# A change to a kernel

A Trainium2 kernel in Tile for eight cores. Each change is traced through the code before it is run; then its result is given, and at the end why.

## The inputs

From the reference program:

~~~python
D_MODEL = 2048
BATCH = 1
SEQ = 256
DEPTH = 2
CHUNK = 64
Q_BLOCK = 128
N_A = DEPTH // 2
N_B = DEPTH - N_A
RWKV_HEAD = 64
RWKV_HEADS = D_MODEL // RWKV_HEAD
DECAY_LORA = max(32, int(round(1.8 * D_MODEL ** 0.5 / 32)) * 32)
AAA_LORA = max(32, int(round(1.8 * D_MODEL ** 0.5 / 32)) * 32)
GN_EPS = 64e-5
DIFF_HEADS = D_MODEL // 256
DIFF_HEAD_DIM = D_MODEL // DIFF_HEADS // 2
SUBLN_EPS = 1e-5
DEEPNORM_ALPHA = (2.0 * DEPTH) ** 0.25
DEEPNORM_BETA = (8.0 * DEPTH) ** -0.25
LN_EPS = 1e-5
DEPTH_2 = 1
N_META = 16
POOL_WIDTH = D_MODEL // 2
POOL_WINDOWS = (2, 4, 8, 16)
N_POOL_GROUPS = len(POOL_WINDOWS)
POOL_GROUP_DIM = POOL_WIDTH // N_POOL_GROUPS
CONV_WIDTH = D_MODEL // 2
CONV_KERNEL = 31
D_FF = 4 * D_MODEL
IN_COLS = POOL_WIDTH + 2 * CONV_WIDTH + 2 * D_MODEL
RMS_EPS = 1e-6
_drawn_inputs = setup_float32
def setup_float32(seed=0):
    out = dict(first_inputs(seed))
    for name, value in second_inputs(seed + 1).items():
        if name != "x":
            out[name + "_2"] = value
    return out
def setup_float32(seed=0):
    import zlib
    import numpy as np
    out = dict(_drawn_inputs(seed))
    spreads = {}
    factors = {'a_mu_lora': 5.28,
     'a_w1': 8.0,
     'a_w2': 8.0,
     'a_k_k': 7.893,
     'a_k_a': 5.662,
     'a_gn_g': 5.921,
     'a_gn_b': 22.965,
     'b_lambda': 8.0,
     'b_subln_g': 7.82,
     'ln_b': 3.906,
     'b_dw_2': 3.358,
     'conv_ln_b_2': 6.52}
    for name, (base, spread) in spreads.items():
        noise = np.random.default_rng([zlib.crc32(name.encode()), seed]).standard_normal(out[name].shape)
        drawn = base * np.exp(spread * noise) if base else spread * noise
        out[name] = __import__('jax').numpy.asarray(drawn.astype(out[name].dtype))
    for name, factor in factors.items():
        out[name] = (out[name] * factor).astype(out[name].dtype)
    return out
def setup_inputs():
    return {k: jnp.asarray(v).astype(jnp.bfloat16) for k, v in setup_float32(0).items()}
~~~

## The kernel

This version passes the check below. Parts that the changes do not touch are left out, as marked.

~~~python
import math
import ml_dtypes
import numpy as np
import concourse.bass as bass
from concourse import mybir
A = mybir.ActivationFunctionType
O = mybir.AluOpType
X = mybir.AxisListType.X
BF = mybir.dt.bfloat16
F32 = mybir.dt.float32
R8 = ("core_a", "core_b", "hbm")
G8 = [list(range(8))]
ALPHA = 4.0 ** 0.25
LAM0 = 0.8 - 0.6 * math.exp(-0.3)
KC = 38.8
EM = math.exp(-0.5)
def input_shard_spec():
    last = (None, None, R8)
    return {
        "a_w_in": (None, None, None, R8),
        "a_w0": (None, R8), "a_w2": last, "a_a0": (None, R8), "a_a2": last,
        "a_k_k": (None, R8), "a_k_a": (None, R8), "a_r_k": (None, R8, None),
        "a_gn_g": (None, R8), "a_gn_b": (None, R8), "a_w_out": (None, R8, None),
        "w_k_shared": (None, R8), "w_v_shared": (None, R8),
        "b_w_out": (None, R8, None), "w_pool_out_2": last, "w_dw_2": last, "b_dw_2": (None, R8),
        "w_conv_out_2": last, "conv_ln_g_2": (None, R8), "conv_ln_b_2": (None, R8), "w_o_2": (None, R8, None), "w_up_2": last,
        "w_down_2": (None, R8, None),
    }
# ... lines 29 to 65 left out
def kernel(tc, ins, outs):
    nc = tc.nc
    V, S, P, T, D = nc.vector, nc.scalar, nc.gpsimd, nc.tensor, nc.sync
# ... lines 69 to 72 left out
    HX = (0, 1)
    with tc.sbuf_pool(name="wp", bufs=1) as wp, tc.sbuf_pool(name="kp", bufs=1) as kp, \
# ... lines 75 to 78 left out
        NB = {}
        def ps(shape, dt=F32):
            return pp.tile(shape, dt, name="ps", tag="ps")
        NB = dict(xs=2, Mo0=2, Mo1=2, Mo2=2, RB=2, KA=2, RK=2, gat=2, sb=2, f=2, sga=2, dc=2, oy=2, m_=2, zf=2, aT=2,
                  xg=2, e_=2, gs2=2, os=2)
        def tmp(shape, dt=BF, tag=None, bufs=None):
            return cur["tp"].tile(shape, dt, name=tag, tag=tag, bufs=bufs or NB.get(tag, 1))
        def mm(out, l, r, a=True, z=True):
            return T.matmul(out, lhsT=l, rhs=r, start=a, stop=z)
        def pin(inst):
            tc.keep_in_program_order(inst)
        def fill(n, src):
            p_ = ps([128, src.shape[1]])
            for _ in range(n):
                pin(mm(p_[:], src[:, 0:128], src))
        def tt(e, out, a, b, op):
            return e.tensor_tensor(out=out, in0=a, in1=b, op=op)
        def ts(e, out, a, s1, op0, s2=None, op1=None):
            if op1 is None:
                e.tensor_scalar(out=out, in0=a, scalar1=s1, scalar2=None, op0=op0)
            else:
                e.tensor_scalar(out=out, in0=a, scalar1=s1, scalar2=s2, op0=op0, op1=op1)
        def act(out, in_, f, **k):
            return S.activation(out=out, in_=in_, func=f, **k)
        def kpv(ap):
            return ap.rearrange("(k p) c -> p k c", p=128)
        def pkv(ap):
            return ap.rearrange("(p k) c -> p k c", p=128)
        def wload(t, src, n, dim=1):
            st = t.shape[1] // n
            for i in range(n):
                D.dma_start(out=t[:, i * st:(i + 1) * st, :], in_=src[:, i * st:(i + 1) * st, :])
        for t in ("sgd", "sgc", "aa", "cs", "pex", "piv", "kk"):
            tmp([128, 2, 256], F32, t)
        xt = wp.tile([128, 2, 2048], BF, name="xt", tag="xt")
# ... lines 114 to 116 left out
        mk = kp.tile([128, 14, 128], BF, name="mk")
        md = masks_d[:, :].rearrange("p (m c) -> p m c", c=128)
        P.dma_start(out=mk[:, 0, :], in_=md[:, 0, :])
        (I_, MD, MO16, MO32, MO64, MDT, MS, MI, MIN, BLK, O2048, O1024, O256, HM) = [mk[:, i, :] for i in range(14)]
        MOFF = [MO16, MO32, MO64]
        mub = kp.tile([128, 6, 16], BF, name="mub")
        P.dma_start(out=mub[:, 4:6, :], in_=ins["a_mu_lora"][0].rearrange("s (p k) -> p s k", k=16))
        P.dma_start(out=mub[:, 0:4, :], in_=ins["a_mu_proj"][0].rearrange("s (p k) -> p s k", k=16))
        rows = kp.tile([128, 2, 128], BF, name="rows")
        V.memset(rows[:], 0.0)
        fill(14, rows[:].rearrange("p a c -> p (a c)"))
        rowe = kp.tile([16, 128], BF, name="rowe")
# ... lines 129 to 137 left out
        lora = wp.tile([128, 4, 16, 96], BF, name="lora", tag="lora")
# ... lines 139 to 141 left out
        xwb = wp.tile([128, 16384], BF, name="xw", tag="w32b")
# ... lines 143 to 145 left out
        xsb = wp.tile([128, 4, 16, 256], BF, name="xsb", tag="big")
# ... lines 147 to 151 left out
        w2 = wp.tile([96, 256], BF, name="w2")
        a2 = wp.tile([96, 256], BF, name="a2")
        w32a = wp.tile([128, 4, 16, 256], BF, name="w32a", tag="w32a")
        wload(w32a[:, 1], pkv(ins["a_w_in"][0][1]), 2)
        D.dma_start(out=w2[:], in_=ins["a_w2"][0])
        D.dma_start(out=a2[:], in_=ins["a_a2"][0])
        wload(w32a[:, 0], pkv(ins["a_w_in"][0][0]), 2)
        D.dma_start(out=mk[:, 1:, :], in_=md[:, 1:, :])
        for i in (2, 3):
            wload(w32a[:, i], pkv(ins["a_w_in"][0][i]), 2)
        gnb = tmp([128, 2, 256], BF, "gnb")
        D.dma_start(out=gnb[:, 0, :], in_=ins["a_gn_g"][:, :].to_broadcast([128, 256]))
        D.dma_start(out=gnb[:, 1, :], in_=ins["a_gn_b"][:, :].to_broadcast([128, 256]))
        bdr = kp.tile([1, 128], BF, name="bdr")
        D.dma_start(out=bdr[:], in_=ins["b_dw_2"][:, :])
        wo1 = wp.tile([128, 2, 2048], BF, name="wo1", tag="wo")
        wload(wo1, kpv(ins["a_w_out"][0]), 2)
        core = kp.tile([128, 640], F32, name="core")
        D.dma_start(out=core[:], in_=core_d[bass.ds(pid_s, 1), :, :].rearrange("o p c -> p (o c)"))
        full = {}
        fr = [0, 0]
        for k, sl, src, n in (("ln_g0", 0, ins["ln_g"][0], 16), ("ln_b0", 0, ins["ln_b"][0], 16),
                              ("ln_g1", 0, ins["ln_g"][1], 16), ("ln_b1", 0, ins["ln_b"][1], 16),
                              ("g_pre", 0, ins["g_pre_mix_2"][0], 16), ("g_post", 0, ins["g_post_mix_2"][0], 16),
                              ("g_pml", 0, ins["g_pre_mlp_2"][0], 16), ("g_pom", 0, ins["g_post_mlp_2"][0], 16),
                              ("dw", 1, ins["w_dw_2"][0].flatten(), 31), ("subln", 1, ins["b_subln_g"][0], 2), ("pscale", 1, ins["pool_scale_2"][0], 8),
                              ("lam", 1, ins["b_lambda"][0].flatten(), 4)):
            D.dma_start(out=rows[fr[sl]:fr[sl] + n, sl, :], in_=src.rearrange("(r c) -> r c", c=128))
            full[k] = (sl, fr[sl], n)
            fr[sl] += n
        wo2 = wp.tile([128, 2, 2048], BF, name="wo2", tag="lora")
        wload(wo2, kpv(ins["b_w_out"][0]), 2)
        wgp = wp.tile([128, 2, 8, 256], BF, name="wgp", tag="xt")
        wgr, wpo = wgp[:, 0], wgp[:, 1]
        D.dma_start(out=wgr, in_=ins["w_pool_grp_2"][0].rearrange("g c d -> (g c) d").rearrange("(k p) d -> p k d", p=128))
        D.dma_start(out=wpo, in_=kpv(ins["w_pool_out_2"][0]))
        cst = kp.tile([128, 6], F32, name="cst")
        for i, v in enumerate((1e-5, 64e-5, 1e-6, KC, -KC, 12.0 * math.log(2.0))):
            V.memset(cst[:, i:i + 1], v)
        EPS5, GNE, EPS6, CKC, CNKC, CLN = [cst[:, i:i + 1] for i in range(6)]
        ones32 = kp.tile([128, 128], F32, name="ones32")
        V.memset(ones32[:], 1.0)
        o2k32 = kp.tile([128, 128], F32, name="o2k32")
        V.memset(o2k32[:], 1.0 / 2048)
        muf = kp.tile([128, 6, 16], F32, name="muf")
        V.tensor_copy(muf[:], mub[:])
        for h in HX:
            for b in range(2):
                pt = ps([128, 8, 128], BF)
                for i in range(8):
                    k = b * 8 + i
                    T.transpose(pt[:, i, :], xt[:, h, k::16], I_)
                o = xT[:, b * 8:b * 8 + 8, 2 + 128 * h:130 + 128 * h]
                if b:
                    act(o, pt[:], A.Copy)
                else:
                    V.tensor_copy(o, pt[:])
        def own_c(k, j):
            return vE[:, own[k] + j:own[k] + j + 1]
        def sig(out, in_ap, shape, bias=None, tag="sgc"):
            c = tmp(shape, F32, tag)
            if bias is None:
                ts(V, c[:], in_ap, -40.0, O.max)
            else:
                for j in range(2):
                    ts(V, c[:, j], in_ap[j], bias[j], O.add, -40.0, O.max)
            act(c[:], c[:], A.Exp, scale=-1.0)
            act(c[:], c[:], A.Ln, bias=1.0)
            act(out, c[:], A.Exp, scale=-1.0)
        for i, w in enumerate((w1, a1)):
            tt(P, w1m[:, i], w, mub[:, 4 + i, :].unsqueeze(2).to_broadcast([128, 16, 96]), O.mult)
        x_ = xT[:, :, 2:258]
        for h in HX:
            hs = slice(128 * h, 128 * h + 128)
            tt(V, xx[:, :, hs], xT[:, :, 1 + 128 * h:129 + 128 * h], x_[:, :, hs], O.subtract)
        vE = kp.tile([128, 16], F32, name="vE")
        pt = ps([128, 16], BF)
        T.transpose(pt[:], rowe[:], mk[0:16, 0, 0:16])
        V.tensor_copy(vE[:], pt[:])
        um0 = kp.tile([128, 16, 16], BF, name="um0")
        def meta_prep():
            tt(V, mss[:, 0:1], mss[:, 0:1], mss[:, 1:2], O.add)
            act(mss[:, 0:1], mss[:, 0:1], A.Ln, scale=1.0 / 2048, bias=EPS6[0:16])
            act(mss[:, 0:1], mss[:, 0:1], A.Exp, scale=-0.5)
            ts(V, mt, mt, mss[:, 0:1], O.mult)
            pt = ps([128, 16, 16], BF)
            for k in range(16):
                i_ = T.transpose(pt[:, k, :], mt[:, k * 128:(k + 1) * 128], mk[0:16, 0, 0:16])
                if k == 0:
                    pin(i_)
            act(um0[:], pt[:], A.Copy)
        xs = {}
        def mix(i):
            m_ = xsb[:, i]
            for k in range(16):
                if i == 1 or i == 0 and k % 4:
                    ts(V, m_[:, k, :], xx[:, k, :], muf[:, i, k:k + 1], O.mult)
                else:
                    act(m_[:, k, :], xx[:, k, :], A.Copy, scale=muf[:, i, k:k + 1])
            for b in range(2):
                sl = slice(8 * b, 8 * b + 8)
                tt(P if i == 2 else V, m_[:, sl, :], m_[:, sl, :], x_[:, sl, :], O.add)
            return m_
        pl = [ps([96, 256]) for _ in range(2)]
        for i, w in enumerate((w1, a1)):
            for k in range(16):
                mm(pl[i][:], w[:, k, :], x_[:, k, :], k == 0, False)
            for k in range(16):
                mm(pl[i][:], w1m[:, i, k, :], xx[:, k, :], False, k == 15)
        xs[1] = mix(1)
        th = tmp([96, 256], F32, "ysq", 2)
        ts(V, th[:], pl[0][:], -20.0, O.max)
        act(th[:], th[:], A.Exp, scale=-2.0)
        act(th[:], th[:], A.Ln, bias=1.0)
        act(th[:], th[:], A.Exp, scale=-1.0)
        mss = tmp([16, 2], F32, "mss")
        junk = tmp([16, 1024], BF, "RB")
        for i in range(2):
            pin(act(junk[:], mt[:, i * 1024:(i + 1) * 1024], A.Square, accum_out=mss[:, i:i + 1]))
        thb = tmp([96, 2, 256], BF, "kr")
        ts(V, thb[:, 0, :], th[:], 2.0, O.mult, -1.0, O.add)
        V.tensor_copy(thb[:, 1, :], pl[1][:])
        pz = [[ps([128, 256]) for j in range(2)] for _ in range(2)]
        def lora2():
            for i, w in enumerate((w2, a2)):
                for j in range(2):
                    mm(pz[i][j][:], w[:, j * 128:(j + 1) * 128], thb[:, i, :])
        def projT(i, m_):
            pj = [ps([128, 256]) for j in range(2)]
            for j in range(2):
                if j and i == 1:
                    lora2()
                for k in range(16):
                    mm(pj[j][:], w32a[:, i, k, j * 128:(j + 1) * 128], m_[:, k, :], k == 0, k == 15)
            return pj
        pj = projT(1, xs[1])
        sg = tmp([128, 2, 256], F32, "sgd")
        sig(sg[:], [p[:] for p in pz[0]], [128, 2, 256], [own_c("a_w0", j) for j in range(2)])
        aa = tmp([128, 2, 256], F32, "aa")
        sig(aa[:], [p[:] for p in pz[1]], [128, 2, 256], [own_c("a_a0", j) for j in range(2)])
        cs = tmp([128, 2, 256], F32, "cs")
        for j in range(2):
            for h in HX:
                hs = slice(128 * h, 128 * h + 128)
                V.tensor_tensor_scan(out=cs[:, j, hs], data0=ones32[:], data1=sg[:, j, hs], initial=0.0, op0=O.mult, op1=O.add)
        tt(V, sg[:], cs[:], sg[:], O.subtract)
        pe = tmp([128, 2], F32, "pe")
        act(pe[:], cs[:, :, 127], A.Exp, scale=-EM)
        pex = tmp([128, 2, 256], F32, "pex")
        act(pex[:], sg[:], A.Exp, scale=-EM, bias=CKC)
        piv = tmp([128, 2, 256], F32, "piv")
        act(piv[:], cs[:], A.Exp, scale=EM, bias=CNKC)
        act(cs[:], cs[:], A.Exp, scale=-EM, bias=CKC)
        rkb = tmp([128, 2, 4], BF, "rkb")
        for j in range(2):
            ts(V, rkb[:, j, :], HM[:, 4 * j:4 * j + 4], own_c("a_r_k", j), O.mult)
        omka = tmp([128, 2], F32, "omka")
        ts(V, omka[:], vE[:, own["a_k_a"]:own["a_k_a"] + 2], -1.0, O.mult, 1.0, O.add)
        PL = tmp([128, 2, 128], F32, "PL")
        for j in range(2):
            ts(V, PL[:, j], BLK, pe[:, j:j + 1], O.mult)
        xs[0] = mix(0)
        kk = tmp([128, 2, 256], F32, "kk")
        kr = tmp([128, 2, 256], BF, "kr")
        for j in range(2):
            ts(V, kk[:, j], pj[j][:], own_c("a_k_k", j), O.mult)
            act(kr[:, j], pj[j][:], A.Copy)
        ksq = tmp([128, 2, 256], BF, "ksq")
        act(ksq[:], kk[:], A.Square)
        pjr = projT(0, xs[0])
        pn = ps([128, 2, 256])
        for j in range(2):
            mm(pn[:, j, :], BLK, ksq[:, j, :])
        rn = tmp([128, 2, 256], F32, "sgc")
        ts(V, rn[:], pn[:], 1e-24, O.max)
        act(rn[:], rn[:], A.Ln, scale=float(2 ** 24))
        act(rn[:], rn[:], A.Exp, scale=-0.5, bias=CLN)
        tt(V, kk[:], kk[:], rn[:], O.mult)
        xs[2] = mix(2)
        k2 = tmp([128, 2, 256], F32, "k2")
        for j in range(2):
            ts(P, k2[:, j], aa[:, j], own_c("a_k_a", j), O.mult, omka[:, j:j + 1], O.add)
        tt(P, k2[:], k2[:], kr[:], O.mult)
        AR = tmp([128, 2, 2, 256], BF, "AR")
        BT = tmp([128, 2, 256], BF, "BT")
        KT = tmp([128, 2, 256], BF, "KT")
        tt(V, AR[:, :, 0, :], kk[:], pex[:], O.mult)
        tt(V, kk[:], kk[:], aa[:], O.mult)
        tt(V, BT[:], kk[:], piv[:], O.mult)
        tt(P, KT[:], k2[:], piv[:], O.mult)
        wgm = xsb[:, 3]
        for b in range(2):
            sl = slice(8 * b, 8 * b + 8)
            pin(tt(P, wgm[:, sl, :], w32a[:, 3, sl, :], mub[:, 3, sl].unsqueeze(2).to_broadcast([128, 8, 256]), O.mult))
        rk = tmp([128, 2, 256], BF, "ksq")
        for j in range(2):
            tt(V, AR[:, j, 1, :], pjr[j][:], cs[:, j], O.mult)
            pin(tt(V, rk[:, j], k2[:, j], pjr[j][:], O.mult))
        Vt = tmp([128, 2, 4, 64], BF, "Vt")
        B1 = tmp([128, 2, 4, 64], F32, "B1")
        G1 = tmp([128, 2, 4, 64], F32, "G1")
        St = tmp([128, 2, 2, 64], BF, "St")
        yTs = kp.tile([128, 2, 2, 128], BF, name="yTs")
        def vproj():
            for h in HX:
                hs = slice(128 * h, 128 * h + 128)
                pj = ps([128, 256])
                for k in range(16):
                    mm(pj[:], xs[2][:, k, hs], w32a[:, 2, k, :], k == 0, k == 15)
                act(Vt[:, h].rearrange("p a b -> p (a b)"), pj[:], A.Copy)
        def bonus():
            bon = tmp([128, 2, 4], F32, "bon")
            for h in HX:
                hs = slice(128 * h, 128 * h + 128)
                pb = ps([128, 4])
                for j in range(2):
                    mm(pb[:], rk[:, j, hs], rkb[:, j, :], j == 0, j == 1)
                V.tensor_copy(bon[:, h], pb[:])
                tt(P, B1[:, h], Vt[:, h], bon[:, h].unsqueeze(2).to_broadcast([128, 4, 64]), O.mult)
                b1f = B1[:, h].rearrange("p a b -> p (a b)")
                tt(P, b1f, b1f, gnb[:, 1, :], O.add)
        def gproj():
            pg = []
            for h in HX:
                pj = ps([128, 256])
                pg.append(pj)
                for k in range(16):
                    mm(pj[:], x_[:, k, 128 * h:128 * h + 128], w32a[:, 3, k, :], k == 0, False)
            yield
            for h in HX:
                hs = slice(128 * h, 128 * h + 128)
                pj = pg[h]
                for k in range(16):
                    i_ = mm(pj[:], xx[:, k, hs], wgm[:, k, :], False, k == 15)
                    if k % 4 == 0:
                        pin(i_)
                    if k % 4 == 3 and k < 15:
                        yield
                gs = tmp([128, 256], F32, "ysq", 2)
                sig(gs[:], pj[:], [128, 256], tag="sgg")
                tt(V, gs[:], gs[:], pj[:], O.mult)
                b1f = B1[:, h].rearrange("p a b -> p (a b)")
                tt(P, b1f, b1f, gs[:], O.mult)
                tt(P, G1[:, h].rearrange("p a b -> p (a b)"), gs[:], gnb[:, 0, :], O.mult)
        def b4(m, n=2):
            return m.unsqueeze(1).to_broadcast([128, n, 128])
        vproj()
        gp = gproj()
        next(gp)
        pair = {}
        scr = [w32a[:, i].rearrange("p (t n) (m c) -> p t (n m) c", t=8, c=128) for i in HX]
        for k in ("Dm", "DT", "AB", "D2", "D2T", "D4", "D4T", "D8"):
            i = len(pair)
            pair[k] = scr[1][:, 2 * i:2 * i + 2] if i < 4 else scr[0][:, 2 * i - 8:2 * i - 6]
        for k, t in (("A1", "sgd"), ("A2", "sgc"), ("A4", "aa"), ("XT0", "cs"), ("X0", "pex"), ("XT1", "piv"), ("X1", "kk"),
                     ("XT2", "k2"), ("RB", "RB"), ("KA", "KA"), ("RK", "RK"), ("XT3", "XT3"), ("X2", "X2")):
            pair[k] = tmp([128, 2, 4, 128], BF, t)
        Mo = tmp([128, 2, 3, 4, 128], BF, "Mo")
        def wkv(h, q):
            hs = slice(128 * h, 128 * h + 128)
            r_ = slice(64 * q, 64 * q + 64)
            u = {k: t[:, h, 2 * q:2 * q + 2, :] for k, t in pair.items()}
            def step(lr, rr, tag, acc=None, eng="a"):
                p_ = ps([128, 2, 128])
                for j in range(2):
                    if acc is not None and eng == "a":
                        mm(p_[:, j, :], I_, acc[:, j, :], True, False)
                    mm(p_[:, j, :], lr[:, j, :], rr[:, j, :], acc is None or eng != "a", True)
                o = u[tag] if tag in u else tmp([128, 2, 128], BF, tag, 4)[:]
                if eng == "a":
                    act(o, p_[:], A.Copy)
                elif acc is not None:
                    tt(V, o, p_[:], acc, O.add)
                else:
                    V.tensor_copy(o, p_[:])
                return o
            pab = ps([128, 2, 128])
            pba = ps([128, 2, 2, 128])
            for j in range(2):
                mm(pab[:, j, :], AR[r_, j, 0, hs], BT[r_, j, hs])
                mm(pba[:, j], BT[r_, j, hs], AR[r_, j, :, hs])
            tt(V, u["Dm"], pab[:], b4(MD), O.mult)
            tt(V, u["DT"], pba[:, :, 0, :], b4(MDT), O.mult)
            act(u["AB"], pab[:], A.Copy)
            tt(V, u["A1"], b4(I_), u["DT"], O.subtract)
            tt(V, u["RB"], pba[:, :, 1, :], b4(MIN), O.mult)
            for l in range(3):
                tt(P, Mo[:, h, l, 2 * q:2 * q + 2, :], u["AB"], b4(MOFF[l]), O.mult)
            yield
            D2 = step(u["DT"], u["Dm"], "D2")
            D2T = step(u["Dm"], u["DT"], "D2T")
            yield
            D4 = step(D2T, D2, "D4")
            D4T = step(D2, D2T, "D4T")
            A2 = step(D2, u["A1"], "A2", u["A1"])
            yield
            D8 = step(D4T, D4, "D8")
            A4 = step(D4, A2, "A4", A2, "v")
            yield
            XT = step(D8, A4, "XT0", A4)
            pka = ps([128, 2, 2, 128])
            for j in range(2):
                mm(pka[:, j], KT[r_, j, hs], AR[r_, j, :, hs])
            tt(V, u["KA"], pka[:, :, 0, :], b4(MS), O.mult)
            tt(V, u["RK"], pka[:, :, 1, :], b4(MI), O.mult)
            yield
            px = ps([128, 2, 128], BF)
            for j in range(2):
                T.transpose(px[:, j, :], XT[:, j, :], I_)
            Xn = u["X0"]
            V.tensor_copy(Xn, px[:])
            for l in range(3):
                Z = step(Mo[:, h, l, 2 * q:2 * q + 2, :], XT, "Z")
                yield
                XT2 = step(Xn, Z, "XT%d" % (l + 1), XT)
                if l < 2:
                    Xn = step(Z, Xn, "X%d" % (l + 1), Xn, "v")
                XT = XT2
                yield
        kt_ = tmp([128, 2, 2, 128], BF, "kt_")
        def ktok():
            pt = ps([128, 2, 2, 128], BF)
            for j in range(2):
                T.transpose(pt[:, 0, j, :], KT[:, j, 0:128], I_)
                T.transpose(pt[:, 1, j, :], BT[:, j, 0:128], I_)
            act(kt_[:, 0], pt[:, 0], A.Copy)
            act(kt_[:, 1], pt[:, 1], A.Copy, scale=-1.0)
        def wtail(h):
            hs = slice(128 * h, 128 * h + 128)
            ix = lambda n: 2 * (n % 2) + n // 2
            KA, RK, RB, XT = [pair[k][:, h] for k in ("KA", "RK", "RB", "XT3")]
            r64 = lambda n: slice(64 * (n % 2), 64 * (n % 2) + 64)
            pw = ps([128, 4, 64])
            for n in range(4):
                mm(pw[:, n, :], KA[:, ix(n), :], Vt[:, h, n, :], True, h == 0)
                if h:
                    mm(pw[:, n, :], AR[:, n // 2, 0, hs], St[:, n // 2, n % 2, :], False, True)
            W_ = tmp([128, 4, 64], BF, "W_")
            V.tensor_copy(W_[:], pw[:])
            pu = ps([128, 4, 64])
            for n in range(4):
                mm(pu[:, n, :], XT[:, ix(n), :], W_[:, n, :])
            U_ = tmp([128, 4, 64], BF, "U_", 2)
            act(U_[:], pu[:], A.Copy)
            if h == 0:
                pS = ps([128, 2, 128])
                for j in range(2):
                    vv = Vt[:, h, 2 * j:2 * j + 2, :].rearrange("p a b -> p (a b)")
                    uu = U_[:, 2 * j:2 * j + 2, :].rearrange("p a b -> p (a b)")
                    mm(pS[:, j, :], kt_[:, 0, j, :], vv, True, False)
                    mm(pS[:, j, :], kt_[:, 1, j, :], uu, False, True)
                tt(V, St[:].rearrange("p a b c -> p a (b c)"), pS[:], PL[:], O.mult)
            py = ps([128, 4, 64])
            for n in range(4):
                mm(py[:, n, :], RK[:, ix(n), :], Vt[:, h, n, :], True, False)
                mm(py[:, n, :], RB[:, ix(n), :], U_[:, n, :], False, h == 0)
                if h:
                    mm(py[:, n, :], AR[:, n // 2, 1, hs], St[:, n // 2, n % 2, :], False, True)
            yield
            ysq = tmp([128, 4, 64], F32, "ysq", 2)
            act(ysq[:], py[:], A.Square)
            st = tmp([128, 2, 4], F32, "st", 2)
            V.tensor_reduce(out=st[:, 0, :], in_=py[:], axis=X, op=O.add)
            V.tensor_reduce(out=st[:, 1, :], in_=ysq[:], axis=X, op=O.add)
            ts(V, st[:], st[:], 1.0 / 64, O.mult)
            var = tmp([128, 4], F32, "var", 2)
            tt(V, var[:], st[:, 0, :], st[:, 0, :], O.mult)
            tt(V, var[:], st[:, 1, :], var[:], O.subtract)
            act(var[:], var[:], A.Ln, bias=GNE)
            act(var[:], var[:], A.Exp, scale=-0.5)
            tt(V, ysq[:], py[:], st[:, 0, :].unsqueeze(2).to_broadcast([128, 4, 64]), O.subtract)
            tt(V, ysq[:], ysq[:], G1[:, h], O.mult)
            tt(V, ysq[:], ysq[:], var[:].unsqueeze(2).to_broadcast([128, 4, 64]), O.mult)
            yo = kp.tile([128, 4, 64], BF, name="yo%d" % h)
            tt(V, yo[:], ysq[:], B1[:, h], O.add)
            yield
            pt = ps([128, 2, 128], BF)
            for j in range(2):
                i_ = T.transpose(pt[:, j, :], yo[:, 2 * j:2 * j + 2, :].rearrange("p a b -> p (a b)"), I_)
                if not j:
                    pin(i_)
            V.tensor_copy(yTs[:, h], pt[:])
            yield
        def drive(gens):
            gens = list(gens)
            while gens:
                for g in list(gens):
                    if next(g, "end") == "end":
                        gens.remove(g)
        wk = [wkv(h, q) for h in HX for q in range(2)]
        def wgo(seq, g_on=True):
            for c in seq:
                for g in wk[:2] if c == "a" else wk[2:]:
                    next(g, 0)
                if g_on:
                    next(gp, 0)
        wgo("a", False)
        meta_prep()
        xo = kp.tile([128, 2, 16, 16], BF, name="xo")
        pt = ps([128, 2, 16, 16], BF)
        for h in HX:
            for k in range(16):
                i_ = T.transpose(pt[:, h, k, :], xo_t[:, h, k * 128:(k + 1) * 128], mk[0:16, 0, 0:16])
                if k == 0:
                    pin(i_)
        act(xo[:], pt[:], A.Copy)
        wgo("ab", False)
        bonus()
        ktok()
        vT = kp.tile([128, 2, 128], F32, name="vT")
        for s_ in range(2):
            pt = ps([128, 128], BF)
            T.transpose(pt[:], rows[:, s_, :], I_)
            act(vT[:, s_, :], pt[:], A.Copy)
        def vec(k):
            s_, c, n = full[k]
            return vT[:, s_, c:c + n]
        def gate(ap, src):
            P.tensor_copy(out=ap, in_=src)
        def coll(dst, src, h, **kw):
            with tc.collective(replica_groups=G8, shared_outs=[dst], sems=1, stream="h%d" % h) as cc:
                inc = cc.remote_dma_broadcast_einops(dst, src, remote_sem=cc.sems[0], **kw)
                cc.wait_inc(cc.sems[0], inc, acquire=[dst])
        def ag_tok(src, h, tag="xg"):
            g_ = tmp([128, 8, 16, 16], BF, tag)
            coll(g_[:], src[:], h, repeat="R p k t -> S p R k t")
            return g_
        def bt(stat, n):
            return stat.unsqueeze(1).to_broadcast([128, n, stat.shape[1]])
        def g16(k):
            return vec(k).unsqueeze(2).to_broadcast([128, 16, 16])
        def rt(ap):
            return ap.rearrange("p (r t) -> p r t", t=16)
        w32f = w32a[:].rearrange("p i k c -> p i (k c)")
        def reduce_tok(w, rhs, nk, h, first=False, split=False):
            sb, rv = [w32f[:, 2 + i, 2048 * h:2048 * h + 2048].rearrange("p (r k t) -> p r k t", r=8, k=16) if first else
                      tmp([128, 8, 16, 16], BF, ("sb", "gat")[i])[:] for i in range(2)]
            for b in range(4):
                p_ = ps([128, 4, 128])
                for c in range(4):
                    kt = 4 * b + c
                    for k in range(nk):
                        mm(p_[:, c, :], w[:, k, kt * 128:(kt + 1) * 128], rhs[:, k, :], k == 0, k == nk - 1)
                o = sb[:, :, 4 * b:4 * b + 4, :].rearrange("p s k t -> p k s t")
                i_ = p_[:].rearrange("p k (s t) -> p k s t", t=16)
                if b % 2:
                    act(o, i_, A.Copy)
                else:
                    V.tensor_copy(o, i_)
                if split and b < 3:
                    yield
            cur["rv%d" % h] = rv
            coll(rv, sb, h, rearrange="R p S k t -> S p R k t")
            yield
            pf = ps([128, 16, 16])
            for r in range(8):
                i_ = mm(pf[:].rearrange("p k t -> p (k t)"), I_, rv[:, r].rearrange("p k t -> p (k t)"), r == 0, r == 7)
                if r == 0:
                    pin(i_)
            cur["pf%d" % h] = pf
        def stats(z, h, eps, mean):
            sq = tmp([128, 16, 16], F32, "ssq")
            act(sq[:], z, A.Square)
            sr = tmp([128, 2, 16], F32, "ssr")
            n = 2 if mean else 1
            if mean:
                V.tensor_reduce(out=sr[:, 1, :], in_=z.rearrange("p k t -> p t k"), axis=X, op=O.add)
            V.tensor_reduce(out=sr[:, 0, :], in_=sq[:].rearrange("p k t -> p t k"), axis=X, op=O.add)
            p_ = ps([128, 2, 16])
            pin(mm(p_[:, 0:n, :].rearrange("p a t -> p (a t)"), o2k32[:], sr[:, 0:n, :].rearrange("p a t -> p (a t)")))
            o = tmp([128, 2, 16], F32, "sso", 2)
            if mean:
                V.tensor_copy(o[:, 1, :], p_[:, 1, :])
                tt(V, o[:, 0, :], o[:, 1, :], o[:, 1, :], O.mult)
                tt(V, o[:, 0, :], p_[:, 0, :], o[:, 0, :], O.subtract)
                act(o[:, 0, :], o[:, 0, :], A.Ln, bias=eps)
            else:
                act(o[:, 0, :], p_[:, 0, :], A.Ln, bias=eps)
            act(o[:, 0, :], o[:, 0, :], A.Exp, scale=-0.5)
            return o[:, 1, :], o[:, 0, :]
        def resid_ln(pf, base, gk, bk, h, out, outb=None):
            zf = tmp([128, 16, 16], F32, "zf")
            V.scalar_tensor_tensor(out=zf[:], in0=base, scalar=ALPHA, in1=pf[:], op0=O.mult, op1=O.add)
            mu, rs = stats(zf[:], h, EPS5, True)
            tt(V, zf[:], zf[:], bt(mu, 16), O.subtract)
            tt(V, zf[:], zf[:], g16(gk), O.mult)
            tt(V, zf[:], zf[:], bt(rs, 16), O.mult)
            if outb is not None:
                tt(V, outb, zf[:], g16(bk), O.add)
            tt(V, out, zf[:], g16(bk), O.add)
        def rms(z, gk, h, out):
            zg = tmp([128, 16, 16], F32, "zg", 1)
            _, rs = stats(z, h, EPS6, False)
            tt(V, zg[:], z, g16(gk), O.mult)
            tt(V, out, zg[:], bt(rs, 16), O.mult)
        def colproj(w, g, c0, nt=16):
            p_ = ps([128, 2, 128])
            for j in range(2):
                for k in range(nt):
                    mm(rt(p_[:, j, :]) if nt == 16 else p_[:, j, :], w[:, k, c0 + j * 128:c0 + (j + 1) * 128], g(k), k == 0, k == nt - 1)
            return p_
        sln = kp.tile([128, 2], F32, name="sln")
        ts(V, sln[:], vec("subln"), 1.0 - LAM0, O.mult)
        kT = kp.tile([128, 2, 256], BF, name="kT")
        vS = kp.tile([128, 2, 256], BF, name="vS")
        x1s = kp.tile([128, 2, 16, 16], F32, name="x1s", tag="x1s")
        x2s = kp.tile([128, 2, 16, 16], F32, name="x2s")
        xgs, ups, res = {}, {}, {}
        def glu(u_, n, dst):
            pv = ps([128, 2, 128])
            for i in range(2):
                for k in range(16):
                    o = pv[:, i, 0:n]
                    mm(rt(o) if n == 128 else o, wi2[:, k, 128 + 128 * i:256 + 128 * i], u_(k), k == 0, k == 15)
            c = tmp([128, 128], F32, "csc")
            ts(V, c[:, 0:n], pv[:, 1, 0:n], -40.0, O.max)
            act(c[:, 0:n], c[:, 0:n], A.Exp, scale=-1.0)
            act(c[:, 0:n], c[:, 0:n], A.Ln, bias=1.0)
            act(c[:, 0:n], c[:, 0:n], A.Exp, scale=-1.0)
            tt(V, dst, c[:, 0:n], pv[:, 0, 0:n], O.mult)
        dgs = {}
        def seg(h):
            hs = slice(128 * h, 128 * h + 128)
            yield from reduce_tok(wo1, yTs[:, h], 2, h, True)
            yield
            xb = tmp([128, 16, 16], BF, "xb", 2)
            resid_ln(cur["pf%d" % h], xo[:, h], "ln_g0", "ln_b0", h, x1s[:, h], xb[:])
            xg = xgs[h] = ag_tok(xb, h)
            yield
            g = lambda k: xg[:, :, k, :]
            pk = colproj(w32b[:, 1], g, 0)
            act(kT[:, :, hs], pk[:], A.Copy)
            yield
            pq = colproj(w32b[:, 0], g, 0)
            qT = tmp([128, 2, 128], BF, "qT")
            act(qT[:], pq[:], A.Copy, scale=128.0 ** -0.5)
            nk = 128 * (h + 1)
            bias = core[:, 0:128] if h == 0 else core[:, 128:384]
            e_ = tmp([128, 2, 256], F32, "e_")
            nm = tmp([128, 2, 2], F32, "nm", 2)
            for m in range(2):
                pS = ps([128, 256])
                mm(pS[:, 0:nk], qT[:, m, :], kT[:, m, 0:nk])
                tt(V, e_[:, m, 0:nk], pS[:, 0:nk], bias, O.add)
                V.tensor_reduce(out=nm[:, m, 0:1], in_=e_[:, m, 0:nk], axis=X, op=O.max, negate=True)
                act(e_[:, m, 0:nk], e_[:, m, 0:nk], A.Exp, bias=nm[:, m, 0:1], accum_out=nm[:, m, 1:2])
            yield
            pv = colproj(w32b[:, 2], g, 0)
            vc = tmp([128, 2, 128], BF, "vc")
            V.tensor_copy(vc[:], pv[:])
            yield
            rc = tmp([128, 2], F32, "rc", 2)
            V.reciprocal(rc[:], nm[:, :, 1])
            tt(V, rc[:, 1:2], rc[:, 1:2], nlam[:], O.mult)
            ts(V, e_[:, 1, 0:nk], e_[:, 1, 0:nk], rc[:, 1:2], O.mult)
            at = tmp([128, 256], BF, "at")
            V.scalar_tensor_tensor(out=at[:, 0:nk], in0=e_[:, 0, 0:nk], scalar=rc[:, 0:1], in1=e_[:, 1, 0:nk], op0=O.mult, op1=O.add)
            yield
            pg = colproj(w32b[:, 3], g, 0)
            yield
            pt = ps([128, 2, 128], BF)
            for b in range(h + 1):
                T.transpose(pt[:, b, :], at[:, b * 128:(b + 1) * 128], I_)
            aT = tmp([128, 2, 128], BF, "aT")
            V.tensor_copy(aT[:, 0:h + 1], pt[:, 0:h + 1])
            pv = ps([128, 2, 128], BF)
            for j in range(2):
# ... lines 719 to 736 left out
            act(rs[:], pr[:], A.Ln, bias=EPS5)
            act(rs[:], rs[:], A.Exp, scale=-0.5)
            tt(V, gs[:], gs[:], bt(rs[:], 2), O.mult)
            oy = tmp([128, 2, 128], BF, "oy")
# ... lines 741 to 765 left out
            for k in range(31):
                mm(pc[:], apad[:, 128 * h + k:128 * h + k + 128], diag[:, k, :], k == 0, False)
            mm(pc[:], oneb[:], bdr[:], False, True)
            ct = tmp([128, 128], F32, "ct", 2)
            act(ct[:], pc[:], A.Copy, accum_out=ds[:, 64:65])
            csq = tmp([128, 128], F32, "tz")
            act(csq[:], pc[:], A.Square, accum_out=ds[:, 65:66])
            pd = ps([128, 128])
            if h == 0:
                mm(pd[:], zmt[:], bmt[:], True, False)
            else:
                mm(pd[:], zS[:, 0, :], band[:, 1, :], True, False)
            mm(pd[:], zS[:, h, :], band[:, 0, :], False, True)
            V.tensor_copy(ds[:, 0:64].bitcast(BF), pd[:])
            dg = dgs[h] = tmp([128, 8, 66], F32, "e_")
# ... lines 781 to 783 left out
            def gates(i):
                pg = colproj(wi2, u, 384 + 256 * i)
                sig(sga[:, i], pg[:], [128, 2, 128], tag="sgg2")
# ... lines 787 to 794 left out
            act(va[:], va[:], A.Ln, bias=EPS5)
            act(va[:], va[:], A.Exp, scale=-0.5)
            cn = tmp([128, 128], BF, "cn")
            ts(V, cn[:], ct[:], sm[:, 0:1], O.subtract, va[:], O.mult)
# ... lines 799 to 803 left out
            ts(V, c1_[:], tz[:], -40.0, O.max)
            act(c1_[:], c1_[:], A.Exp, scale=-1.0)
            act(c1_[:], c1_[:], A.Ln, bias=1.0)
            act(c1_[:], c1_[:], A.Exp, scale=-1.0)
            cb_ = tmp([128, 128], BF, "cb")
            tt(V, cb_[:], c1_[:], tz[:], O.mult)
# ... lines 810 to 856 left out
            for n, (lo, hi) in enumerate(((0, 4), (4, 8), (8, 12), (12, 16))):
# ... lines 858 to 860 left out
                o = os_[:, lo * 128:hi * 128]
                i_ = pt[:, 0:hi - lo].rearrange("p a b -> p (a b)")
                if n % 2:
                    act(o, i_, A.Copy)
                else:
                    V.tensor_copy(o, i_)
            og = wp.tile([16, 8, 2048], BF, name="og%d" % h, tag=("w32a", "w32b")[h])
            ov = outs[0][0, 128 * h:128 * h + 128, :].rearrange("(r t) c -> t r c", t=16)
            cl = [slice(1024 * b, 1024 * b + 1024) for b in range(2)]
            with tc.collective(replica_groups=G8, shared_outs=[og[:, :, c] for c in cl], sems=2, stream="h%d" % h) as cc:
                incs = [cc.remote_dma_broadcast_einops(og[:, :, c], os_[:, c], remote_sem=cc.sems[b], repeat="R p c -> S p R c")
# ... lines 872 to 880 left out
        def run(seq):
            for c in seq.split():
                if c[0] == "~":
                    fill(int(c[1:]), mk[:, 0:4, :].rearrange("p a c -> p (a c)"))
                    continue
                h = int(c[0].isupper())
                assert names[done[h]] == c.lower(), (names[done[h]], c)
                done[h] += 1
                next((ga, gb)[h])
        def wpiece(c0, col, n, dep):
            gate(wi2[0:1, 0, c0:c0 + 1], dep)
            D.dma_start(out=wi2[:, :, c0:c0 + n], in_=wi[:, :, bass.ds(pid_s * n + col, n)])
        def first(t):
            return t[0:1, 0, 0, 0:1]
        def load(t, src, lo, hi, by, dep):
            for i in range(lo, hi, by):
                gate(t[0:1, i, 0:1], dep)
                D.dma_start(out=t[:, i:i + by, :], in_=src[:, i:i + by, :])
        wgo("abaab")
        wgo("aab")
        for _ in gp:
            pass
        w32b = wp.tile([128, 4, 16, 256], BF, name="w32b", tag="w32b")
# ... lines 904 to 908 left out
        big = wp.tile([128, 16384], BF, name="big", tag="big")
        wi2 = big[:, 0:14336].rearrange("p (k c) -> p k c", k=16)
        wco = big[:, 14336:].rearrange("p (k c) -> p k c", k=8)
        wi = kpv(ins["w_in_2"][0])
        wgo("aabaab")
        wta, wtb = wtail(0), wtail(1)
        next(wta)
        wgo("b")
        next(wta)
        wgo("bbb")
        run("~4")
        next(wta)
        wgo("b")
        pin(tt(P, wpo, wpo, vec("pscale").unsqueeze(2).to_broadcast([128, 8, 256]), O.mult))
        run("a")
        run("~2")
        next(wtb)
        run("~2")
        next(wtb)
        c1.__exit__(None, None, None)
        c3 = tc.sbuf_pool(name="tp2", bufs=1, reuse_waits="tile")
        cur["tp"] = c3.__enter__()
        run("~3 b1 ~5")
        for i in range(2):
            wpiece(128 * i, 1024 * i, 128, first(cur["rv0"]))
        next(wtb)
        run("~3 b2")
        wgT, wcb = wgr, wpo
        for g in range(4):
            pt = ps([128, 2, 256], BF)
            for ct in range(2):
                for dt in range(2):
                    T.transpose(pt[:, dt, ct * 128:(ct + 1) * 128], wgr[:, 2 * g + ct, dt * 128:(dt + 1) * 128], I_)
            act(wgT[:, 2 * g:2 * g + 2, :], pt[:], A.Copy)
        for g in range(4):
            pc = ps([128, 2, 256])
            for ct in range(2):
                for dt in range(2):
                    mm(pc[:, ct, :], wgT[:, 2 * g + dt, ct * 128:(ct + 1) * 128], wpo[:, 2 * g + dt, :], dt == 0, dt == 1)
            act(wcb[:, 2 * g:2 * g + 2, :], pc[:], A.Copy)
        run("A")
        plm = kp.tile([128, 2], F32, name="plm")
# ... lines 951 to 953 left out
        pq = ps([128, 2])
        pin(mm(pq[:], ones32[:], plm[:]))
        le = kp.tile([128, 2], F32, name="le")
        act(le[:], pq[:], A.Exp)
        nlam = kp.tile([128, 1], F32, name="nlam")
# ... lines 959 to 964 left out
        w_up = wp.tile([128, 16, 1024], BF, name="w_up", tag="w32a")
# ... lines 966 to 970 left out
        wo3 = wp.tile([128, 2, 2048], BF, name="wo3", tag="wo")
# ... lines 972 to 975 left out
        for k in range(0, 31, 8):
            n = min(8, 31 - k)
            gate(diag[0:1, k, 0:1], first(cur["rv0"]))
            tt(P, diag[:, k:k + n, :], I_.unsqueeze(1).to_broadcast([128, n, 128]),
               dwc[:, k:k + n].unsqueeze(2).to_broadcast([128, n, 128]), O.mult)
        run("e0 C2 D0 e1 C3g C3")
        band = kp.tile([128, 2, 128], BF, name="band")
        V.tensor_copy(band[:].rearrange("p a b -> p (a b)"), core[:, 384:640])
        um = kp.tile([128, 16, 16], BF, name="um")
        tt(V, um[:], um0[:], g16("g_pre"), O.mult)
        apad = kp.tile([128, 286], BF, name="apad")
        P.memset(apad[:, 0:14], 0.0)
        zmt = kp.tile([16, 128], BF, name="zmt")
# ... lines 989 to 992 left out
        bmt = kp.tile([16, 128], BF, name="bmt")
        P.dma_start(out=bmt[:], in_=band[112:128, 1, :])
        glu(lambda k: um[:, k, :], 16, apad[:, 14:30])
        zS = kp.tile([128, 2, 128], BF, name="zS")
        oneb = kp.tile([1, 128], BF, name="oneb")
# ... lines 998 to 1001 left out
        w_dn = wp.tile([128, 8, 2048], BF, name="w_dn", tag="w32b")
# ... lines 1003 to 1006 left out
        hs_ = kp.tile([128, 2, 16, 16], F32, name="hs_", tag="x1s")
# ... lines 1008 to 1017 left out
~~~

## The check

Each version is built for the chip and then run in the instruction-level simulator with its race detector on. The run must end, and the outputs must be finite and agree with the reference within bounds. A version can fail by a data race, a semaphore race, a deadlock, NaN or inf, wrong values, a read of memory that it has not written, or a refusal by the build. The simulator fills memory that was never written with NaN and refuses most reads of bytes that still belong to an earlier tile. Tile gives a tile its slot at its first write; tiles of one tag take their slots in the order in which the code first writes them, while other ready work may be reordered; a deadlock over slots is found when the kernel is built.

## Change 1, to the kernel above

~~~diff
--- before.py
+++ after.py
@@ -340,9 +340,7 @@
         tt(V, BT[:], kk[:], piv[:], O.mult)
         tt(P, KT[:], k2[:], piv[:], O.mult)
         wgm = xsb[:, 3]
-        for b in range(2):
-            sl = slice(8 * b, 8 * b + 8)
-            pin(tt(P, wgm[:, sl, :], w32a[:, 3, sl, :], mub[:, 3, sl].unsqueeze(2).to_broadcast([128, 8, 256]), O.mult))
+        pin(tt(P, wgm[:, 0:8, :], w32a[:, 3, 0:8, :], mub[:, 3, 0:8].unsqueeze(2).to_broadcast([128, 8, 256]), O.mult))
         rk = tmp([128, 2, 256], BF, "ksq")
         for j in range(2):
             tt(V, AR[:, j, 1, :], pjr[j][:], cs[:, j], O.mult)
@@ -383,9 +381,9 @@
                 pj = pg[h]
                 for k in range(16):
                     i_ = mm(pj[:], xx[:, k, hs], wgm[:, k, :], False, k == 15)
-                    if k % 4 == 0:
+                    if k % 8 == 0:
                         pin(i_)
-                    if k % 4 == 3 and k < 15:
+                    if k == 7:
                         yield
                 gs = tmp([128, 256], F32, "ysq", 2)
                 sig(gs[:], pj[:], [128, 256], tag="sgg")
@@ -396,6 +394,10 @@
         def b4(m, n=2):
             return m.unsqueeze(1).to_broadcast([128, n, 128])
         vproj()
+        for k in range(8, 16):
+            i_ = act(wgm[:, k, :], w32a[:, 3, k, :], A.Copy, scale=muf[:, 3, k:k + 1])
+            if k == 8:
+                pin(i_)
         gp = gproj()
         next(gp)
         pair = {}
@@ -546,6 +548,9 @@
                 if g_on:
                     next(gp, 0)
         wgo("a", False)
+        next(gp)
+        next(gp)
+        wgo("b", False)
         meta_prep()
         xo = kp.tile([128, 2, 16, 16], BF, name="xo")
         pt = ps([128, 2, 16, 16], BF)
@@ -555,7 +560,7 @@
                 if k == 0:
                     pin(i_)
         act(xo[:], pt[:], A.Copy)
-        wgo("ab", False)
+        wgo("a")
         bonus()
         ktok()
         vT = kp.tile([128, 2, 128], F32, name="vT")
~~~

### Trace

1. The hunks, in order.
 - Hunk 1: the Pool product into `wgm` shrinks from two halves to k 0..7 of `xsb[:, 3]`.
 - Hunk 2: in `gproj`, pins go on k 0 and 8, and the yields on k 3, 7, 11 become one yield at k 7 per h.
 - Hunk 3: after `vproj()`, ScalarE writes `wgm[:, k, :]` for k 8..15 from `w32a[:, 3, k, :]` with scale `muf[:, 3, k:k + 1]`; the first is pinned.
 - Hunk 4: after `wgo("a", False)` come two `next(gp)` and `wgo("b", False)`, ahead of `meta_prep()`.
 - Hunk 5: `wgo("ab", False)` becomes `wgo("a")`, which now also steps `gp`, still ahead of `bonus()`.

2. Hunk 1. The kept instruction covers `sl` = 0:8: `w32a[:, 3, 0:8, :]` is [128, 8, 256] and the `mub` broadcast is [128, 8, 256]. All operands are SBUF, so Pool is legal. Half of `wgm` is still owed, k 8..15.

3. Hunk 3: are k 8..15 written before they are read, and with the right factor? `V.tensor_copy(muf[:], mub[:])` copies all six rows, so `muf[:, 3, k]` is the fp32 form of the same `mub[:, 3, k]`. The scale is a [128, 1] SBUF operand, which the Trainium skill allows for an ACTIVATE's scale. `w32a[:, 3]` was loaded by `wload(w32a[:, i], ...)` for i = 2, 3. The eight writes, k = 8, 9, ... 15, come before `gp = gproj()`, and the first reader of `wgm` is `mm(pj[:], xx[:, k, hs], wgm[:, k, :], False, k == 15)`, after the first yield. Tile therefore sees write, then read. `scr` reuses only `w32a[:, 0]` and `w32a[:, 1]`, and `reduce_tok` uses slices 2 and 3 only later. This place closes.

4. Hunk 2 and PSUM. The group for each h opens with `k == 0` over `x_` and closes with `k == 15` over `wgm`. Each h has its own `ps` tile of [128, 256] fp32, 1 KiB. Both tiles stay live across yields, as they already did; the new schedule holds them for less program text. The accumulation still has one start and one stop per group, so a k 7 split changes no sum.

5. Do the generators end where expected? `gproj` now suspends three times:
 - next 1: the `x_` matmuls of both h, then the bare `yield`;
 - next 2: h = 0, k 0..7, then the yield at k == 7;
 - next 3: h = 0, k 8..15, the h = 0 epilogue, then h = 1, k 0..7, then the yield;
 - next 4: h = 1, k 8..15, the h = 1 epilogue, end.

 The bare `next(gp)` after `vproj()` is number 1 and the two new bare ones are numbers 2 and 3, so no StopIteration escapes. Number 4 comes through `next(gp, 0)` inside `wgo`. Later calls return 0, and `for _ in gp` is empty.

6. The `wkv` step counts. Before: "a", "ab" gives a = 2, b = 1 ahead of `bonus()`. After: "a", "b", "a" gives a = 2, b = 1. With "abaab", "aab", "aabaab" the a total is 2 + 3 + 2 + 4 = 11. For b it is 1 + 2 + 1 + 2 = 6, then "b", "bbb", "b" add 5, giving 11. The body yields 5 times before the loop and 6 times in it, 11 in all, so `XT3` is made as before for both halves. No fault there.

7. What does the epilogue in next 3 touch? After k 15 of h = 0 it runs `gs = tmp([128, 256], F32, "ysq", 2)`, `sig(gs[:], pj[:], ...)`, `tt(V, gs[:], gs[:], pj[:], O.mult)`, and then `b1f = B1[:, h].rearrange(...)` with `tt(P, b1f, b1f, gs[:], O.mult)`. So `B1[:, 0]` is an input as well as the output. Who wrote it? `B1 = tmp([128, 2, 4, 64], F32, "B1")` only names the tile. The only other writers printed are in `bonus()`: `tt(P, B1[:, h], Vt[:, h], bon[:, h]...)` and `tt(P, b1f, b1f, gnb[:, 1, :], O.add)`.

8. Where does `bonus()` stand against next 3? Old text: next 1, `wgo("a", False)`, `meta_prep()`, `wgo("ab", False)`, `bonus()`, then `wgo("abaab")`, the first with `g_on` true. With old yields at k 3, 7, 11, every epilogue fell after `bonus()`. New text: `wgo("a", False)`, next 2, next 3, `wgo("b", False)`, `meta_prep()`, the `xo` block, `wgo("a")` with next 4, and only then `bonus()`. Both epilogues now precede it in program order.

9. Could Tile's dependency tracking put `bonus()` first? It follows the traced accesses: the epilogue multiply is traced first, as read and write of `B1[:, 0]`, and the write in `bonus()` comes after it as a later write. Dependencies keep the multiply ahead; nothing can turn the read into one of a later value. Since the multiply is the first write to the tile, the slot of `B1` is given there, and the same instruction reads all 256 fp32 per partition of `B1[:, 0]` that no instruction wrote under that name.

10. What follows downstream if the read were let through? `bonus()` would overwrite `B1[:, h]` with the bonus plus `gnb[:, 1, :]`, so the NaN of unwritten bytes would be wiped, but the factor `gs` would be missing. `G1` would be right, as it reads only `gs` and `gnb`. Then `tt(V, yo[:], ysq[:], B1[:, h], O.add)` would add an ungated term, a finite wrong value. That is a second consequence, met later than the read itself.

11. Remaining places. `sgg` and the two `ysq` slots: `th` is done with by `thb`, and the two `gs` fill two slots whose readers are traced before `wtail` asks for more. The ScalarE writes next to the `act(Vt...)` copies share no bytes with them. `gnb` was loaded early, so moving `G1` up is harmless.

12. Weighing. The `wgm` split, the PSUM groups and the step counts hold. The certain fault is the Pool multiply on `B1[:, 0]` in next 3, on every schedule, before any write of `B1`; `B1[:, 1]` repeats it in next 4. The forecast is a failure first met as a read of unwritten memory; NaN on the way, or wrong values from the lost gate, would show only if that read were passed over.

Verdict before the run: it reads memory that it has not written, or goes out of bounds (chance of passing: 2 in 100).

### Result

The version read memory that it had not written, or went out of bounds.

~~~text
concourse.bass_interp.WorkerFailure: Worker process crashed during simulation: 1 (exit code 1), 2 (exit code 1), 3 (exit code 1), 4 (exit code 1), 5 (exit code 1), 6 (exit code 1), 7 (exit code 1), 8 (exit code 1)
Worker 1 raised RuntimeError: Attempt to read data for sbuf tensor B1_540 (id: 54) accessed memory that's uninitialized
(The other workers' errors are in this exception's `raised`, and on stderr.)
~~~

## Trying a fix

Steps 7 to 9 found it: `B1_540` is the tile `B1`, read by the Pool multiply in next 3 before `bonus()` writes it; next 4 repeats it for h = 1. One `bonus()` ahead of both covers both halves and keeps the early `gproj`.

~~~diff
--- before.py
+++ after.py
@@ -549,4 +549,5 @@
                     next(gp, 0)
         wgo("a", False)
+        bonus()
         next(gp)
         next(gp)
@@ -562,5 +563,4 @@
         act(xo[:], pt[:], A.Copy)
         wgo("a")
-        bonus()
         ktok()
         vT = kp.tile([128, 2, 128], F32, name="vT")
~~~

`bonus()` reads `Vt`, `rk`, `rkb` and `gnb`, all written above its new place, and fills both halves of `B1` before either gate multiply. It takes `ps` tiles while `gproj` holds two, as it did before the change, and the step counts stay at 11. The risk left is a slot or pinned-order conflict from the earlier `gproj` steps, which the crash could have hidden. That risk is small, since each epilogue waits only on work traced before it. Chance of passing: 90 in 100.

The patched version passed the check.

The pass confirms that one `bonus()` ahead of next 2 cures the read of `B1` for both h; the patched version was not run on a chip. The early `gproj` steps and the `wgm` split stay. It gives up the place of `bonus()` after `meta_prep()` and the `xo` block in the text. By the code, `bonus()` between the two added `next(gp)` calls would serve too, as next 2 holds no epilogue; that was not run. The run tested both hunks together.

## Why change 1 failed

The rule is that of program order: Tile keeps conflicting accesses to a tile in the order in which they are traced, so a later write cannot feed an earlier read, and an in-place multiply needs its input written by then. In the passing kernel `False` in both `wgo` calls ahead of `bonus()` kept `gproj` at its first yield.

A chip would be harmed too (not run): the multiply would act on stale bytes, `bonus()` would then overwrite `B1[:, h]`, and the gate `gs` would be lost from the `B1` term of `yo`; the `G1` term would keep it.

The trace in hindsight. The forecast was right, and by the true cause. Steps 7 and 8 decided it, and both hold. The recount of steps 5 and 6 agrees as well.

The result settles the read of `B1`; the lost gate in step 10 follows from the code, but no run shows it. The patched version does not have that second fault, since its gate multiplies come after `bonus()`. Its pass also gives the `wgm` split, the PSUM groups and the earlier `gproj` steps a simulator run without complaint, which settles nothing for a chip.

To carry over. When a change moves yields in a generator or adds steps to it, list what each `next` now executes, and check that whatever it reads, in-place operands included, has been written earlier in program order.
